# A change to a kernel

A Trainium2 kernel in raw Bass. Each change is traced through the code before it is run; then its result is given, and at the end why.

## The inputs

From the reference program:

~~~python
D_MODEL = 1024
BATCH = 1
SEQ = 2048
DEPTH = 1
CHUNK = 64
Q_BLOCK = 128
EPS = 1e-6
MLA_HEADS = 8
MLA_NOPE = 64
MLA_ROPE = 32
MLA_V = 64
MLA_QK = MLA_NOPE + MLA_ROPE
Q_LORA = 768
KV_LORA = 256
ROPE_THETA = 10000.0
MLA_WIDTH = MLA_HEADS * MLA_V
HG_HEADS = 8
HG_DK = 64
HG_DV = 64
HG_KEY_WIDTH = HG_HEADS * HG_DK
HG_WIDTH = HG_HEADS * HG_DV
HG_BLOCK = 32
N_BRANCH = 2
IN_SPLITS = (Q_LORA, KV_LORA, MLA_ROPE, MLA_WIDTH,
             HG_KEY_WIDTH, HG_KEY_WIDTH, HG_WIDTH, HG_WIDTH,
             N_BRANCH * D_MODEL)
D_IN = sum(IN_SPLITS)
kernel_name = "hybrid_mla_hgrn2_gated_merge"
_drawn_inputs = setup_inputs
def setup_inputs(seed: int = 0) -> dict:
    key = jax.random.key(seed)
    ks = jax.random.split(key, 14)
    def nrm(k, shape, fan_in):
        return jax.random.normal(k, shape, jnp.float32) * (fan_in ** -0.5)
    def gain(k, shape):
        return 1.0 + 0.02 * jax.random.normal(k, shape, jnp.float32)
    return {
        "x": jax.random.normal(ks[0], (BATCH, SEQ, D_MODEL), jnp.float32),
        "g_pre": gain(ks[1], (DEPTH, D_MODEL)),
        "w_in": nrm(ks[2], (DEPTH, D_MODEL, D_IN), D_MODEL),
        "b_gate": 0.01 * jax.random.normal(ks[3], (DEPTH, N_BRANCH * D_MODEL), jnp.float32),
        "g_q": gain(ks[4], (DEPTH, Q_LORA)),
        "w_uq": nrm(ks[5], (DEPTH, Q_LORA, MLA_HEADS * MLA_QK), Q_LORA),
        "g_kv": gain(ks[6], (DEPTH, KV_LORA)),
        "w_ukv": nrm(ks[7], (DEPTH, KV_LORA, MLA_HEADS * (MLA_NOPE + MLA_V)), KV_LORA),
        "lb_logits": 0.1 * jax.random.normal(ks[8], (DEPTH + 1, HG_KEY_WIDTH), jnp.float32),
        "g_hgrn": gain(ks[9], (DEPTH, HG_DV)),
        "w_branch_a": nrm(ks[10], (DEPTH, MLA_WIDTH, D_MODEL), MLA_WIDTH),
        "w_branch_b": nrm(ks[11], (DEPTH, HG_WIDTH, D_MODEL), HG_WIDTH),
        "w_out": nrm(ks[12], (DEPTH, D_MODEL, D_MODEL), D_MODEL),
        "g_post": gain(ks[13], (DEPTH, D_MODEL)),
    }
def setup_inputs(seed=0):
    import zlib
    import numpy as np
    out = dict(_drawn_inputs(seed))
    spreads = {}
    factors = {'b_gate': 8.0, 'g_q': 8.0, 'g_kv': 8.0, 'g_hgrn': 3.768, 'g_post': 3.88}
    for name, (base, spread) in spreads.items():
        noise = np.random.default_rng([zlib.crc32(name.encode()), seed]).standard_normal(out[name].shape)
        drawn = base * np.exp(spread * noise) if base else spread * noise
        out[name] = __import__('jax').numpy.asarray(drawn.astype(out[name].dtype))
    for name, factor in factors.items():
        out[name] = (out[name] * factor).astype(out[name].dtype)
    return out
~~~

## The kernel

This version passes the check below. Parts that the changes do not touch are left out, as marked.

~~~python
import numpy as np
import concourse.bass as bass
from concourse import mybir
from contextlib import ExitStack
from collections import namedtuple
F32 = mybir.dt.float32
F32R = mybir.dt.float32r
ALU = mybir.AluOpType
ACT = mybir.ActivationFunctionType
AX = mybir.AxisListType
ds = bass.ds
P = 128
S = 2048
D = 1024
KD = D // P
TT = S // P
BLK = 512
NB = S // BLK
TPB = BLK // P
EPS = 1e-6
HEADS = 8
NOPE, ROPE, VD = 64, 32, 64
QK = NOPE + ROPE
Q_LORA, KV_LORA = 768, 256
KQ, KKV = Q_LORA // P, KV_LORA // P
# ... lines 26 to 33 left out
W = HEADS * VD
# ... lines 35 to 43 left out
N_LORA = KQ + KKV
T_HQ = N_LORA
T_HF = T_HQ + KW
T_PE = T_HF + KW
T_ML = T_PE + 1
# ... lines 49 to 55 stand in the diff
    pe.matmul(out, a_hi, b_lo, start=False, stop=False)
    return pe.matmul(out, a_lo, b_hi, start=False, stop=last)
def clear_semaphores(nc, sems):
# ... lines 59 to 61 left out
def input_projection(nc, hT_hi, hT_lo, shared, x, g_pre, w_in, b_gate, lb_logits, g_hgrn, ident_d, causal_d,
                     projT, gateTok, hgTok):
    sems = []
    with ExitStack() as ctx:
        def sb(name, shape, dt=F32):
            return ctx.enter_context(nc.sbuf_tensor(name, shape, dt))
        def sem(name):
            sems.append(nc.alloc_semaphore(name))
# ... lines 70 to 82 left out
        rstd = sb("rstd", [P, TT])
        bank = ctx.enter_context(nc.psum_tensor("bankA", [P, 8, BLK], F32))
        const_in = sem("const_in")
        const_set = sem("const_set")
# ... lines 87 to 89 left out
        std_ready = sem("std_ready")
# ... lines 91 to 109 left out
        v_hi = sem("v_hi")
# ... lines 111 to 391 left out
class Shared:
    def __init__(self, nc, ctx):
        def sb(name, shape, dt=F32):
            return ctx.enter_context(nc.sbuf_tensor("shared_" + name, shape, dt))
# ... lines 396 to 402 left out
        self.bias = small[:, 0:2 * KD]
# ... lines 404 to 414 left out
class Small:
    def __init__(self, nc, ctx):
        def sb(name, shape, dt=F32):
            return ctx.enter_context(nc.sbuf_tensor("small_" + name, shape, dt))
        self.ident = sb("ident", [P, P])
        self.fold = sb("fold", [P, VD])
        self.early_q = sb("early_q", [P, P], F32R)
        self.late_k = sb("late_k", [P, P], F32R)
        self.mask_raw = sb("mask_raw", [P, 2, P])
        self.chunk_min = sb("chunk_min", [P, 2, NB])
        self.least = sb("least", [P, 2])
        self.sums = sb("sums", [P, NB, TPB, 2])
        self.total = sb("total", [P, TPB])
        self.inv = sb("inv", [P, TPB])
def merge_logits_and_recurrence(nc, hT_hi, hT_lo, shared, w_in, projT, hgTok, oB):
# ... lines 430 to 435 left out
    with ExitStack() as ctx:
        def sb(name, shape, dt=F32):
            return ctx.enter_context(nc.sbuf_tensor("d_" + name, shape, dt))
# ... lines 439 to 463 left out
        ident, causal, bias, gain, lb, span = shared.ident, shared.causal, shared.bias, shared.gain, shared.lb, shared.span
        inside = sb("inside", [P, BLK], mybir.dt.bfloat16)
        eps = sb("eps", [P, 1])
        bank = ctx.enter_context(nc.psum_tensor("bankD", [P, 8, BLK], F32))
        B_SCORE, B_TURN, B_UPD = 2, (4, 7), 5
        const_set = sem("const_set")
# ... lines 470 to 515 left out
        sq_ready = sem("sq_ready")
# ... lines 517 to 527 left out
        def is_first(n):
            return isinstance(n, int) and n == 0
        with nc.Block() as block:
# ... lines 531 to 791 left out
            def _(pe):
# ... lines 793 to 851 left out
                with pe.Fori(0, UNITS) as n:
                    for g in range(NB * KD):
# ... lines 854 to 875 left out
                        elif j == NB - 1 and k == KD // 2 - 1:
                            last.then_inc(half_used, 1)
    clear_semaphores(nc, sems)
PE_ROWS, ROT_ROWS = slice(NOPE, QK), slice(QK, P)
def latent_projections(nc, small, projT, g_q, g_kv, w_uq, w_ukv, rope_d, ident_d, qnT, qpT, knT, kpT, vTok):
# ... lines 881 to 886 stand in the diff
    X1, X2, X_END = W, W + P, W + 2 * P
    KV, Q = 0, 1
    NORMS = ((KV, 0), (KV, 1), (KV, 2), (Q, 0), (KV, 3), (Q, 1), (Q, 2), (Q, 3))
    NORM_AT = {norm: n for n, norm in enumerate(NORMS)}
    TILES = (tuple(range(KQ, N_LORA)), tuple(range(KQ)))
    N_WKV, N_WQ = 2 * KKV, 3 * KQ
    sems = []
    with ExitStack() as ctx:
        def sb(name, shape, dt=F32):
            return ctx.enter_context(nc.sbuf_tensor("b_" + name, shape, dt))
        def sem(name):
            sems.append(nc.alloc_semaphore("b_" + name))
# ... lines 899 to 901 left out
        wk_hi = sb("wk_hi", [P, KKV, W], F32R)
        wk_lo = sb("wk_lo", [P, KKV, W], F32R)
        wv_hi = sb("wv_hi", [P, KKV, W], F32R)
        wv_lo = sb("wv_lo", [P, KKV, W], F32R)
        out = sb("out", [P, OUTS, 2, BLK], F32R)
        turned = sb("turned", [P, TURNED, BLK])
        cross = sb("cross", [P, 2, BLK])
# ... lines 909 to 916 stand in the diff
        k_cs = sb("k_cs", [NB * HALF_ROPE, 2, BLK])
        k_t = sb("k_t", [NB * HALF_ROPE, 2, BLK])
# ... lines 919 to 926 left out
        rstd = sb("rstd", [P, 2, TT])
        bank = ctx.enter_context(nc.psum_tensor("bankB", [P, 8, BLK], F32))
        const_in = sem("const_in")
        const_set = sem("const_set")
# ... lines 931 to 937 left out
        sq_ready = sem("sq_ready")
        sq_added = sem("sq_added")
        c_hi_ready = sem("c_hi_ready")
        c_ready = [sem("ckv_ready"), sem("cq_ready")]
        sums_done = sem("sums_done")
        std_ready = sem("std_ready")
# ... lines 944 to 948 left out
        turned_ready = sem("turned_ready")
# ... lines 950 to 952 left out
        v_hi = sem("v_hi")
# ... lines 954 to 957 left out
        k_hi = sem("k_hi")
        k_lo = sem("k_lo")
# ... lines 960 to 965 stand in the diff
            return slice(blk * BLK, (blk + 1) * BLK)
        wkv_v = wkv_raw[:].rearrange("p k (h n) -> p k h n", n=P)
        wq_v = wq_raw[:].rearrange("p k (h n) -> p k h n", n=QK)
        def per_head(ap, n):
            return ap.rearrange("p (h n) -> p h n", n=n)
        KV_PARTS = [(hi[:, k], lo[:, k], wkv_v[:, k, :, n0:n0 + NOPE], NOPE, KQ + k)
                    for hi, lo, n0 in ((wk_hi, wk_lo, 0), (wv_hi, wv_lo, NOPE)) for k in range(KKV)]
# ... lines 973 to 998 left out
        for blk in (1, 2):
# ... lines 1000 to 1002 left out
        PREPARED_AT = {c: n for n, c in enumerate(PREPARED)}
        BLOCKS = [(KV, blk) for blk in range(NB)] + [(Q, blk) for blk in range(NB)]
        EVICTIONS = (KV_EV, Q_EV)
        def banks_read(pe):
            pe.wait_ge(turned_ready, turn_use(Q, NB - 1, Q_EV - 1) + 1)
            pe.wait_ge(rs_ready, len(NORMS))
            pe.wait_ge(std_ready, len(NORMS))
# ... lines 1010 to 1016 stand in the diff
                    for h in range(HEADS):
                        sp.dma_start(cos_sin[h * HALF_ROPE:(h + 1) * HALF_ROPE, part],
                                     rope_d[row:row + HALF_ROPE, block_cols(blk)]).then_inc(cs_in, 16)
            def load_k():
                for blk in range(NB):
                    to, cols = slice(blk * HALF_ROPE, (blk + 1) * HALF_ROPE), block_cols(blk)
                    for part, row in ((0, NOPE), (1, QK + HALF_ROPE)):
                        rows = slice(NOPE + part * HALF_ROPE, NOPE + (part + 1) * HALF_ROPE)
# ... lines 1025 to 1032 left out
            def store(g, blk, i):
# ... lines 1034 to 1038 left out
                for part in range(2):
                    src = out[:, e % OUTS, part].bitcast(F32)
# ... lines 1041 to 1050 left out
            def stored_up_to(n):
                for slot, s in enumerate(stored):
                    sp.wait_ge(s, 32 * ((n - slot + OUTS - 1) // OUTS))
# ... lines 1054 to 1064 left out
            for g, blk in BLOCKS:
                for i in range(EVICTIONS[g]):
                    if g == KV and i == KV_EV - 2 and blk + 2 < NB:
                        sp.wait_ge(prod_done, number(KV, blk + 1, 0))
                        load_c(blk + 2, KV)
                    if g == Q and i == X_AT and blk + 2 < NB:
                        sp.wait_ge(prod_done, number(Q, blk + 1, 0))
                        load_c(blk + 2, Q)
# ... lines 1073 to 1082 stand in the diff
                        attend.load_first_keys(sp)
                    if (g, blk, i) == (Q, 1, X_AT):
                        sp.wait_ge(k_stored, 16 * 4 * NB)
                        attend.load_first_shared_key(sp)
# ... lines 1087 to 1098 left out
        def gpsimd(pool):
            pool.memset(eps[:], EPS).then_inc(const_set, 1)
            pool.memset(ones[:], 1.0).then_inc(const_set, 1)
            def split_out(g, blk, i):
                e, use = number(g, blk, i), turn_use(g, blk, i)
                pool.wait_ge(out_hi, use + 1)
                pool.tensor_tensor(out[:, e % OUTS, 1], turned[:, use % TURNED], out[:, e % OUTS, 0].bitcast(F32), ALU.subtract)\
                    .then_inc(out_lo, 1)
# ... lines 1107 to 1113 stand in the diff
                act.activation(per_head(hi, n), raw, ACT.Copy, scale=gain[:, k:k + 1]).then_inc(w_hi_ready, 1)
            def prepare(g, blk, m):
                tile, n, u = TILES[g][m], PREPARED_AT[g, blk, m], blk % 2
                act.wait_ge(c_in[u][g], blk // 2 * 16 + 16)
                if m == 0:
                    if blk > 0:
                        act.wait_ge(sums_done, NORM_AT[g, blk - 1] + 1)
                    dst = acc[:, g]
                else:
# ... lines 1123 to 1132 stand in the diff
                cols = slice(blk * TPB, (blk + 1) * TPB)
                act.activation(std[:, g, cols], bank[:, B_SUMS, n * TPB:(n + 1) * TPB], ACT.Sqrt, bias=eps[:, 0:1],
                               scale=1.0 / (KV_LORA, Q_LORA)[g]).then_inc(std_ready, 1)
            def take_spread(g, blk):
# ... lines 1137 to 1142 left out
                act.activation(rs[:, g], bank[:, B_SPREAD], ACT.Copy, scale=(1.0, -SCALE)[g]).then_inc(rs_ready, 1)
            def evict(g, blk, i):
                e = number(g, blk, i)
                if e >= OUTS:
                    act.wait_ge(stored[e % OUTS], e // OUTS * 32)
                if g == KV and i >= V_AT:
# ... lines 1149 to 1155 stand in the diff
                    act.activation(out[:, e % OUTS, 0], turned[:, use % TURNED], ACT.Copy).then_inc(out_hi, 1)
            def round_shared_key(y):
# ... lines 1158 to 1160 left out
                act.activation(k_out[:, 0], k_t[:, 0], ACT.Copy).then_inc(k_hi, 1)
            act.wait_ge(const_in, 48)
# ... lines 1163 to 1170 left out
            for g, blk in BLOCKS:
                if g == KV or blk > 0:
                    take_spread(g, blk)
                for i in range(EVICTIONS[g]):
                    evict(g, blk, i)
                    for job in BESIDE.get((g, blk, i), ()):
                        if job[0] == "c":
                            prepare(*job[1:])
                        else:
# ... lines 1180 to 1185 stand in the diff
                        take_spread(Q, 0)
                    if g == Q and blk == 0 and i in (1, 3):
                        round_shared_key(i // 2)
                if g == KV and blk + 1 < NB:
                    root(KV, blk + 1)
                if (g, blk) == (KV, NB - 1):
# ... lines 1192 to 1198 stand in the diff
                dve.wait_ge(w_hi_ready, m + 1)
                dve.scalar_tensor_tensor(per_head(lo, n), raw, gain[:, k:k + 1], per_head(hi, n).bitcast(F32),
                                         ALU.mult, ALU.subtract).then_inc(w_ready, 1)
            def prepare(g, blk, m):
                tile, n, u = TILES[g][m], PREPARED_AT[g, blk, m], blk % 2
                dve.wait_ge(sq_ready, n + 1)
                if n > 0:
                    dve.wait_ge(sq_added, n)
                if m == 0:
                    dve.sem_inc(sq_added, 1)
# ... lines 1209 to 1215 stand in the diff
                dve.wait_ge(std_ready, NORM_AT[g, blk] + 1)
                dve.reciprocal(rstd[:, g, cols], std[:, g, cols]).then_inc(rstd_ready, 1)
            def scaled_table(blk):
                dve.wait_ge(cs_in, 16 * 2 * HEADS * (blk + 1))
                dve.wait_ge(rs_ready, NORM_AT[Q, blk] + 1)
                for part in range(2):
                    dve.tensor_tensor(cs_q[:, part], cos_sin[:, part], rs[:, Q], ALU.mult).then_inc(cs_ready, 1)
            def turn_free(use):
                if use >= TURNED:
                    dve.wait_ge(out_lo, use - TURNED + 1)
            def scale(g, blk, i):
                e, use = number(g, blk, i), turn_use(g, blk, i)
# ... lines 1228 to 1244 stand in the diff
                turn_free(u1)
                dve.tensor_tensor(y1, x1, cs_q[:, 0], ALU.mult).then_inc(cross_ready, 1)
                dve.tensor_tensor(cross[:, 1], x1, cs_q[:, 1], ALU.mult).then_inc(cross_ready, 1)
                dve.wait_ge(prod_done, e2 + 1)
                dve.tensor_tensor(cross[:, 0], x2, cs_q[:, 1], ALU.mult).then_inc(cross_ready, 1)
                turn_free(u2)
                dve.tensor_tensor(y2, x2, cs_q[:, 0], ALU.mult).then_inc(cross_ready, 1)
# ... lines 1252 to 1273 left out
            for g, blk in BLOCKS:
                for i in range(EVICTIONS[g]):
                    if g == KV and i >= V_AT:
# ... lines 1277 to 1283 stand in the diff
                        if job[0] == "c":
                            prepare(*job[1:])
# ... lines 1286 to 1294 left out
                    inverse(KV, blk + 1)
                if (g, blk) == (KV, NB - 1):
# ... lines 1297 to 1303 stand in the diff
                n = NORM_AT[g, blk]
                pe.wait_ge(sq_added, PREPARED_AT[g, blk, len(TILES[g]) - 1] + 1)
                if n > 0:
                    pe.wait_ge(std_ready, n)
                for t in range(TPB):
                    last = pe.matmul(bank[:, B_SUMS, n * TPB + t:n * TPB + t + 1], acc[:, g, t * P:(t + 1) * P], ones[:],
                                     start=True, stop=True)
                last.then_inc(sums_done, 1)
            def spread(g, blk):
# ... lines 1313 to 1316 left out
                for t in range(TPB):
                    at = blk * TPB + t
# ... lines 1319 to 1321 left out
            def bank_read(e):
                g = KV if e < Q_FIRST else Q
                blk, i = (e - number(g, 0, 0)) // EVICTIONS[g], (e - number(g, 0, 0)) % EVICTIONS[g]
                if g == KV and i >= V_AT:
                    pe.wait_ge(v_lo, blk * TPB + i - V_AT + 1)
                elif i < X_AT:
                    pe.wait_ge(turned_ready, turn_use(g, blk, i) + 1)
                else:
                    pe.wait_ge(cross_ready, blk * 4 + 2 * (i - X_AT + 1))
# ... lines 1331 to 1334 left out
            for g, blk in BLOCKS:
                u = blk % 2
                for i in range(EVICTIONS[g]):
                    e = number(g, blk, i)
                    if i == 0:
                        pe.wait_ge(c_ready[g], (blk + 1) * len(TILES[g]))
                        if blk == 0:
# ... lines 1342 to 1364 stand in the diff
TURN_RING = 3
LED = 2 * TPB + 1
# ... lines 1367 to 1371 left out
    for row in [*range(LED, TT), *range(LED)]:
# ... lines 1373 to 1381 left out
def attention(nc, small, latent, qnT, qpT, knT, kpT, vTok, ident_d, oA):
    STEPS = attention_schedule()
    CHUNK_AT, CHUNKS = {}, 0
    PIECE_AT, PIECES = {}, 0
    TURN_AT, TURNS = {}, 0
    TILE_AT, TILES = {}, 0
# ... lines 1388 to 1391 left out
        for piece in range(i // (2 * TPB) + 1):
# ... lines 1393 to 1402 left out
    def s_bank(i, c):
        b, r = i // TPB, i % TPB
        return (c + (r if b == 0 else 2 * (r % 2) if b == 1 else 3 * r if b == 2 else 0)) % 4
    def chunks_of(i, piece):
        b = i // TPB
        cut = min(1 if s_bank(i, 0) == 3 else 2, b + 1)
        return (0, cut) if piece == 0 else (cut, b + 1)
    def pieces_before(i, c):
        need = 0
        for (t, piece), at in PIECE_AT.items():
            if t < i:
                used = {s_bank(t, x) for x in range(*chunks_of(t, piece))}
                if s_bank(i, c) in used:
                    need = max(need, at + 1)
        return need or PIECE_AT[TT - 1, s_bank(i, c) // 2] + 1 - PIECES
    def width(i, c):
        return BLK if c < i // TPB else (i % TPB + 1) * P
    sems = []
    with ExitStack() as ctx:
        def sb(name, shape, dt=F32):
            return ctx.enter_context(nc.sbuf_tensor(name, shape, dt))
        def sem(name):
            sems.append(nc.alloc_semaphore("c_" + name))
            return sems[-1]
        RING = 6
        k_sb, v_sb, q_sb = [], [], []
# ... lines 1429 to 1432 left out
        probs = [sb(f"probs{b}", [P, TPB, (b + 1) * BLK]) for b in range(NB)]
# ... lines 1434 to 1436 left out
        ident, fold, early_q, late_k, mask_raw = small.ident, small.fold, small.early_q, small.late_k, small.mask_raw
        chunk_min, least, sums, total, inv = small.chunk_min, small.least, small.sums, small.total, small.inv
        turn_first = ctx.enter_context(nc.psum_tensor("turn_first", [P, BLK], F32))
        o_acc = ctx.enter_context(nc.psum_tensor("o_acc", [P, BLK], F32))
        scores = ctx.enter_context(nc.psum_tensor("scores", [P, 4, BLK], F32))
        turn_rest = ctx.enter_context(nc.psum_tensor("turn_rest", [P, 2, BLK], F32))
        turn = [turn_first[:], turn_rest[:, 0], turn_rest[:, 1]]
        const_in = sem("const_in")
        const_set = sem("const_set")
        mask_set = sem("mask_set")
        first_k = sem("first_k")
        first_v = sem("first_v")
        first_q = [sem(f"first_q{blk}") for blk in range(NB)]
        head_in = [sem("head_in0"), sem("head_in1")]
        head_done = sem("head_done")
        qk_done = sem("qk_done")
        chunk_min_done = sem("chunk_min_done")
        least_ready = sem("least_ready")
        exp_done = sem("exp_done")
        turned = sem("turned")
# ... lines 1457 to 1462 left out
        o_ready = sem("o_ready")
        o_stored = [sem("o_stored0"), sem("o_stored1")]
        def is_first(h):
            return isinstance(h, int) and h == 0
        def load_first_keys(sp):
            for part in range(2):
                sp.dma_start(k_sb[0][0:NOPE, part].bitcast(F32), knT[0, part, 0:NOPE]).then_inc(first_k, 16)
            sp.dma_start(v_sb[0][:].bitcast(F32), vTok[0]).then_inc(first_v, 16)
        def load_first_shared_key(sp):
            for part in range(2):
                sp.dma_start(k_sb[0][PE_ROWS, part].bitcast(F32), kpT[part]).then_inc(first_k, 16)
        def load_first_queries(sp, blk):
            cols = slice(blk * BLK, (blk + 1) * BLK)
# ... lines 1476 to 1480 left out
        def first_counts(act, dve, pe):
            if act is not None:
                act.sem_inc(exp_done, 1)
                act.sem_inc(o_copied, 1)
            if dve is not None:
                dve.sem_inc(turn_read, 1)
                for s in o_stored:
# ... lines 1488 to 1493 stand in the diff
            for part in range(2):
                sp.dma_start(k_sb[1][PE_ROWS, part].bitcast(F32), kpT[part]).then_inc(head_in[1], 16)
            def load_head(i, u):
                for part in range(2):
                    sp.dma_start(q_sb[u][0:NOPE, part].bitcast(F32),
                                 qnT[ds(i, 1), part, u * NOPE:(u + 1) * NOPE].rearrange("o p n -> (o p) n"))\
                      .then_inc(head_in[u], 16)
                    for y in range(2):
                        sp.dma_start(q_sb[u][NOPE + y * (ROPE // 2):NOPE + (y + 1) * (ROPE // 2), part].bitcast(F32),
# ... lines 1503 to 1524 left out
        def masks(pool):
# ... lines 1526 to 1528 left out
            pool.memset(mask_raw[0:1, 1, CHUNK:P], MASKED).then_inc(mask_set, 1)
            pool.wait_ge(mask_set, 3)
# ... lines 1531 to 1549 stand in the diff
                at = TILE_AT[tile]
                act.wait_ge(turned, h * TURNS + (TURN_AT[tile] + 1))
                act.wait_ge(pv_done, h * TILES + (at + 2))
                act.activation(pT[:, at % RING, 0, r0 * P:], turn[TURN_AT[tile] % TURN_RING][:, r0 * P:], ACT.Copy)\
                   .then_inc(hi_ready, 1)
            act.wait_ge(latent.k_stored, 16 * 4 * NB)
            def head(h, more):
                for i, tiles, done, o_block in STEPS:
                    row_of = h + 1 if i is not None and i < LED else h
                    if done is not None:
                        act.wait_ge(pv_done, h * TILES + (TILE_AT[done, TPB * (done + 1) - 1] + RING + 2))
                        if done > 0:
                            act.wait_ge(turned, h * TURNS + (TURN_AT["o", done - 1] + 1))
                        act.activation(oT[:], o_acc[:], ACT.Copy).then_inc(o_copied, 1)
# ... lines 1564 to 1596 stand in the diff
                at = TILE_AT[tile]
                dve.wait_ge(hi_ready, h * TILES + (at + 1))
                dve.tensor_tensor(pT[:, at % RING, 1, r0 * P:], turn[TURN_AT[tile] % TURN_RING][:, r0 * P:],
                                  pT[:, at % RING, 0, r0 * P:].bitcast(F32), ALU.subtract).then_inc(turn_read, 1)
# ... lines 1601 to 1608 left out
            def outputs(h, b):
                at = TURN_AT["o", b]
                n = h * NB + (b + 1)
                dve.wait_ge(inv_ready, n)
                dve.wait_ge(turned, h * TURNS + (at + 1))
                dve.wait_ge(o_stored[b % 2], h * 32 + (b // 2 * 16 + 16))
                dve.tensor_tensor(o_out[:, b % 2], turn[at % TURN_RING][:, 0:TPB * VD].rearrange("p (t n) -> p t n", n=VD),
                                  inv[:].unsqueeze(2).to_broadcast([P, TPB, VD]), ALU.mult).then_inc(o_ready, 1)
                dve.wait_ge(o_ready, n)
                dve.sem_inc(turn_read, 1)
# ... lines 1619 to 1652 stand in the diff
                if at < 3:
                    pe.wait_ge(turn_read, h * TURNS + 1)
                else:
                    pe.wait_ge(turn_read, h * TURNS + (at - 1))
# ... lines 1657 to 1662 left out
            def values(h, tile, u):
                b, j = tile
                r0 = max(0, j - TPB * b)
                at = TILE_AT[tile]
                pe.wait_ge(turn_read, h * TURNS + (TURN_AT[tile] + 2))
                if j == 0:
                    pe.wait_ge(o_copied, h * NB + (b + 1))
                dst = o_acc[:, r0 * P:]
                end = TPB * (b + 1) - 1
# ... lines 1672 to 1681 stand in the diff
                for i, tiles, done, o_block in STEPS:
                    if not tiles:
                        for tile in before:
# ... lines 1685 to 1698 stand in the diff
                    for tile in tiles[:TURN_RING]:
                        transposes(h, tile)
                    for tile in before:
# ... lines 1702 to 1705 left out
                    before = tiles
                    if o_block is not None:
                        at = TURN_AT["o", o_block]
                        pe.wait_ge(o_copied, h * NB + (o_block + 2))
                        pe.wait_ge(turn_read, h * TURNS + (at - 1))
                        for r in range(TPB):
                            last = pe.matmul(turn[at % TURN_RING][:, r * VD:(r + 1) * VD], oT[:, r * P:(r + 1) * P], fold[:], start=r == 0,
                                             stop=r == TPB - 1, skip_group_check=True)
                        last.then_inc(turned, 1)
# ... lines 1715 to 1725 stand in the diff
                    head(pair, u, True)
            for u in range(2):
# ... lines 1728 to 1734 stand in the diff
        latent_sems, latent = latent_projections(nc, small, projT, g_q, g_kv, w_uq, w_ukv, rope_d, ident_d, qnT, qpT, knT, kpT, vTok)
        attend_sems, attend = attention(nc, small, latent, qnT, qpT, knT, kpT, vTok, ident_d, oA)
    with nc.Block() as block:
        @block.sync
        def _(sp):
            latent.sync(sp, attend)
            attend.sync(sp)
        @block.gpsimd
        def _(pool):
            attend.masks(pool)
            latent.gpsimd(pool)
# ... lines 1746 to 1762 stand in the diff
    sems = []
    with ExitStack() as ctx:
        def sb(name, shape, dt=F32):
            return ctx.enter_context(nc.sbuf_tensor("e_" + name, shape, dt))
        def sem(name):
            sems.append(nc.alloc_semaphore("e_" + name))
# ... lines 1769 to 1775 left out
        with nc.sbuf_tensor("e_first_in", [P, 2 * TPB, 2, BLK], F32) as first_in:
# ... lines 1777 to 1792 left out
        rstd = sb("rstd", [P, 1])
        bank = ctx.enter_context(nc.psum_tensor("bankE", [P, 8, BLK], F32))
        B_TURN = 4
        const_in = sem("const_in")
        const_set = sem("const_set")
# ... lines 1798 to 1808 left out
        turned = sem("turned")
# ... lines 1810 to 1821 left out
        std_ready = sem("std_ready")
# ... lines 1823 to 1827 left out
        Q = 2 * TPB
# ... lines 1829 to 1832 left out
        def is_first(blk):
            return isinstance(blk, int) and blk == 0
# ... lines 1835 to 2074 left out
def hybrid_mla_hgrn2_gated_merge(nc, x, g_pre, w_in, b_gate, g_q, w_uq, g_kv, w_ukv, lb_logits, g_hgrn,
                                 w_branch_a, w_branch_b, w_out, g_post, ident, rope, causal, result):
    def scratch(name, *shape):
        return nc.dram_tensor(name, shape, F32).ap()
# ... lines 2079 to 2100 left out
    half = ROPE // 2
# ... lines 2102 to 2107 left out
def kernel(**inputs):
# ... lines 2109 to 2117 left out
    for name, a in data.items():
        arrays[f"in_{name}_dram"] = np.ascontiguousarray(a)
        args.append(nc.dram_tensor(f"in_{name}_dram", a.shape, mybir.dt.from_np(a.dtype), kind="ExternalInput").ap())
    args.append(nc.dram_tensor("out_0_dram", (S, D), F32, kind="ExternalOutput").ap())
# ... lines 2122 to 2124 left out
~~~

## The check

Each version is built for the chip and then run in the instruction-level simulator with its race detector on. The run must end, and the outputs must be finite and agree with the reference within bounds. A version can fail by a data race, a semaphore race, a deadlock, NaN or inf, wrong values, a read of memory that it has not written, or a refusal by the build. The simulator fills memory that was never written with NaN and refuses most reads of bytes that still belong to an earlier tile.

## Change 1, to the kernel above

~~~diff
--- before.py
+++ after.py
@@ -49,7 +49,7 @@
 N_FM = T_ML + 2 * KD
 SEG_COLS = (C_HI, C_GA, C_GB)
 Latent = namedtuple("Latent", "sync gpsimd scalar vector tensor k_stored banks_read")
-Attend = namedtuple("Attend", "sync masks scalar vector tensor load_first_keys load_first_shared_key load_first_queries first_counts")
+Attend = namedtuple("Attend", "sync masks scalar vector tensor load_first_keys load_first_shared_key load_first_queries first_counts first_scores first_minima first_exponentials")
 def three_products(pe, out, a, b, first, last):
     (a_hi, a_lo), (b_hi, b_lo) = a, b
     pe.matmul(out, a_hi, b_hi, start=first, stop=False)
@@ -881,6 +881,8 @@
     V_AT, KV_EV = PAIRS, PAIRS + TPB
     X_AT, Q_EV = PAIRS, PAIRS + 2
     Q_FIRST, E_END = NB * KV_EV, NB * (KV_EV + Q_EV)
+    E_LAST = E_END - Q_EV
+    ROWS_BESIDE = {(1, NB - 1, i): rows for i, rows in enumerate(((0, 1), (2, 3), (4, 5), (6,), (7,), (8,)))}
     RING, OUTS, TURNED = 6, 4, 3
     B_SPREAD, B_SUMS = 6, 7
     HALF_ROPE = ROPE // 2
@@ -909,8 +911,10 @@
         cos_sin = sb("cos_sin", [P, 2, BLK])
         cs_q = sb("cs_q", [P, 2, BLK])
         rs = sb("rs", [P, 2, BLK])
-        c_hi = sb("c_hi", [P, 2, N_LORA, BLK], F32R)
-        c_lo = sb("c_lo", [P, 2, N_LORA, BLK], F32R)
+        c_hi, c_lo = [], []
+        for u in range(2):
+            c_hi.append(sb(f"c_hi{u}", [P, N_LORA, BLK], F32R))
+            c_lo.append(sb(f"c_lo{u}", [P, N_LORA, BLK], F32R))
         wq_hi = sb("wq_hi", [P, KQ, X_END], F32R)
         wq_lo = sb("wq_lo", [P, KQ, X_END], F32R)
         k_x = sb("k_x", [NB * HALF_ROPE, 2, BLK])
@@ -960,6 +964,8 @@
         k_stored = sem("k_stored")
         def number(g, blk, i):
             return blk * KV_EV + i if g == KV else Q_FIRST + blk * Q_EV + i
+        def bank_of(e):
+            return e % RING if e < E_LAST else (0, 1, B_SUMS)[(e - E_LAST) % 3]
         def turn_use(g, blk, i):
             return blk * PAIRS + i if g == KV else NB * PAIRS + blk * Q_EV + i
         def block_cols(blk):
@@ -1010,7 +1016,7 @@
         def sync(sp, attend):
             def load_c(blk, g):
                 first, end = TILES[g][0], TILES[g][-1] + 1
-                sp.dma_start(c_lo[:, blk % 2, first:end].bitcast(F32),
+                sp.dma_start(c_lo[blk % 2][:, first:end].bitcast(F32),
                              projT[first:end, :, block_cols(blk)].rearrange("k p n -> p k n")).then_inc(c_in[blk % 2][g], 16)
             def load_cs(blk):
                 for part, row in ((0, NOPE), (1, QK + HALF_ROPE)):
@@ -1073,10 +1079,10 @@
                     store(g, blk, i)
                     if (g, blk, i) == (Q, 0, 2):
                         store_k(0)
-                    if g == Q and blk > 0 and i == X_AT + 1:
-                        stored_up_to(number(Q, blk, X_AT))
+                    if g == Q and blk > 0 and i == 1:
+                        stored_up_to(number(Q, blk, 0))
                         attend.load_first_queries(sp, blk - 1)
-                    if (g, blk, i) == (Q, 1, 1):
+                    if (g, blk, i) == (Q, 1, 2):
                         sp.wait_ge(w_ready, len(W_PARTS))
                         sp.wait_ge(prod_done, Q_FIRST)
                         stored_up_to(Q_FIRST)
@@ -1107,7 +1113,7 @@
             for g, blk in BLOCKS:
                 for i in range(V_AT if g == KV else Q_EV):
                     split_out(g, blk, i)
-        def scalar(act):
+        def scalar(act, attend):
             act.wait_ge(const_set, 2)
             def round_weights(m):
                 hi, lo, raw, n, k = W_PARTS[m]
@@ -1123,10 +1129,10 @@
                     dst = sq[:, n % 2]
                     if n >= 2:
                         act.wait_ge(sq_added, n - 1)
-                act.activation(dst, c_lo[:, u, tile].bitcast(F32), ACT.Square).then_inc(sq_ready, 1)
+                act.activation(dst, c_lo[u][:, tile].bitcast(F32), ACT.Square).then_inc(sq_ready, 1)
                 if blk >= 2:
                     act.wait_ge(prod_done, number(g, blk - 1, 0))
-                act.activation(c_hi[:, u, tile], c_lo[:, u, tile].bitcast(F32), ACT.Copy).then_inc(c_hi_ready, 1)
+                act.activation(c_hi[u][:, tile], c_lo[u][:, tile].bitcast(F32), ACT.Copy).then_inc(c_hi_ready, 1)
             def root(g, blk):
                 n = NORM_AT[g, blk]
                 act.wait_ge(sums_done, n + 1)
@@ -1149,7 +1155,7 @@
                     t = blk * TPB + i - V_AT
                     act.wait_ge(prod_done, e + 1)
                     act.activation(out[:, e % OUTS].rearrange("p a (h c n) -> p (a h) c n", c=2, n=VD)[:, :, 0],
-                                   per_head(bank[:, e % RING], VD), ACT.Copy, scale=rstd[:, KV, t:t + 1]).then_inc(v_hi, 1)
+                                   per_head(bank[:, bank_of(e)], VD), ACT.Copy, scale=rstd[:, KV, t:t + 1]).then_inc(v_hi, 1)
                 else:
                     use = turn_use(g, blk, i)
                     act.wait_ge(turned_ready, use + 1)
@@ -1180,6 +1186,8 @@
                             if job[1] == 0:
                                 act.wait_ge(wq_in, 16)
                             round_weights(N_WKV + job[1])
+                    for row in ROWS_BESIDE.get((g, blk, i), ()):
+                        attend.first_exponentials(act, row)
                     if (g, blk, i) == (KV, 2, 5):
                         root(Q, 0)
                     if (g, blk, i) == (KV, 2, 7):
@@ -1192,7 +1200,7 @@
                     root(Q, 1)
                 if g == Q and 0 < blk < NB - 1:
                     root(Q, blk + 1)
-        def vector(dve):
+        def vector(dve, attend):
             dve.wait_ge(const_in, 48)
             def split_weights(m):
                 hi, lo, raw, n, k = W_PARTS[m]
@@ -1209,7 +1217,7 @@
                 else:
                     dve.tensor_tensor(acc[:, g], acc[:, g], sq[:, n % 2], ALU.add).then_inc(sq_added, 1)
                 dve.wait_ge(c_hi_ready, n + 1)
-                dve.tensor_tensor(c_lo[:, u, tile], c_lo[:, u, tile].bitcast(F32), c_hi[:, u, tile].bitcast(F32), ALU.subtract)\
+                dve.tensor_tensor(c_lo[u][:, tile], c_lo[u][:, tile].bitcast(F32), c_hi[u][:, tile].bitcast(F32), ALU.subtract)\
                    .then_inc(c_ready[g], 1)
             def inverse(g, blk):
                 cols = slice(blk * TPB, (blk + 1) * TPB)
@@ -1228,17 +1236,17 @@
                 dve.wait_ge(prod_done, e + 1)
                 dve.wait_ge(rs_ready, NORM_AT[g, blk] + 1)
                 turn_free(use)
-                dve.tensor_tensor(turned[:, use % TURNED], bank[:, e % RING], rs[:, g], ALU.mult).then_inc(turned_ready, 1)
+                dve.tensor_tensor(turned[:, use % TURNED], bank[:, bank_of(e)], rs[:, g], ALU.mult).then_inc(turned_ready, 1)
             def split_value(blk, i):
                 e, t = number(KV, blk, i), blk * TPB + i - V_AT
                 dve.wait_ge(v_hi, t + 1)
                 o = out[:, e % OUTS].rearrange("p a (h c n) -> p (a h) c n", c=2, n=VD)
-                dve.scalar_tensor_tensor(o[:, :, 1], per_head(bank[:, e % RING], VD), rstd[:, KV, t:t + 1],
+                dve.scalar_tensor_tensor(o[:, :, 1], per_head(bank[:, bank_of(e)], VD), rstd[:, KV, t:t + 1],
                                          o[:, :, 0].bitcast(F32), ALU.mult, ALU.subtract).then_inc(v_lo, 1)
             def rotate(blk):
                 e1, e2 = number(Q, blk, X_AT), number(Q, blk, X_AT + 1)
                 u1, u2 = turn_use(Q, blk, X_AT), turn_use(Q, blk, X_AT + 1)
-                x1, x2 = bank[:, e1 % RING], bank[:, e2 % RING]
+                x1, x2 = bank[:, bank_of(e1)], bank[:, bank_of(e2)]
                 y1, y2 = turned[:, u1 % TURNED], turned[:, u2 % TURNED]
                 dve.wait_ge(cs_ready, blk * 2 + 2)
                 dve.wait_ge(prod_done, e1 + 1)
@@ -1277,7 +1285,9 @@
                         split_value(blk, i)
                     elif i < X_AT:
                         scale(g, blk, i)
-                    elif i == X_AT:
+                    for row in ROWS_BESIDE.get((g, blk, i), ()):
+                        attend.first_minima(dve, row)
+                    if g == Q and i == X_AT:
                         scaled_table(blk)
                         rotate(blk)
                     for job in BESIDE.get((g, blk, i), ()):
@@ -1297,7 +1307,7 @@
                     inverse(Q, 1)
                 if g == Q and 0 < blk < NB - 1:
                     inverse(Q, blk + 1)
-        def tensor(pe):
+        def tensor(pe, attend):
             pe.wait_ge(const_in, 48)
             pe.wait_ge(const_set, 2)
             def sums(g, blk):
@@ -1342,23 +1352,30 @@
                             pe.wait_ge(w_ready, KKV if g == KV else N_WKV + N_WQ)
                     if (g, blk, i) == (KV, 0, V_AT):
                         pe.wait_ge(w_ready, N_WKV)
-                    if e >= RING:
-                        bank_read(e - RING)
-                    dst, depth = bank[:, e % RING], len(TILES[g])
+                    users = [x for x in range(e) if bank_of(x) == bank_of(e)]
+                    if users:
+                        bank_read(users[-1])
+                    elif bank_of(e) == B_SUMS:
+                        pe.wait_ge(std_ready, len(NORMS))
+                    dst, depth = bank[:, bank_of(e)], len(TILES[g])
                     for k, tile in enumerate(TILES[g]):
                         of = slice(i % V_AT * P, (i % V_AT + 1) * P) if g == KV else slice(i * P, (i + 1) * P)
                         if g == KV and i < V_AT:
-                            a, b = (wk_hi[:, k, of], wk_lo[:, k, of]), (c_hi[:, u, tile], c_lo[:, u, tile])
+                            a, b = (wk_hi[:, k, of], wk_lo[:, k, of]), (c_hi[u][:, tile], c_lo[u][:, tile])
                         elif g == KV:
-                            a, b = (c_hi[:, u, tile, of], c_lo[:, u, tile, of]), (wv_hi[:, k], wv_lo[:, k])
+                            a, b = (c_hi[u][:, tile, of], c_lo[u][:, tile, of]), (wv_hi[:, k], wv_lo[:, k])
                         else:
-                            a, b = (wq_hi[:, k, of], wq_lo[:, k, of]), (c_hi[:, u, tile], c_lo[:, u, tile])
+                            a, b = (wq_hi[:, k, of], wq_lo[:, k, of]), (c_hi[u][:, tile], c_lo[u][:, tile])
                         last = three_products(pe, dst, a, b, k == 0, k == depth - 1)
                     last.then_inc(prod_done, 1)
                     if (g, blk, i) in SUMS_AFTER:
                         sums(*SUMS_AFTER[g, blk, i])
                     if (g, blk, i) in SPREAD_AFTER:
                         spread(*SPREAD_AFTER[g, blk, i])
+                    if (g, blk, i) == (Q, NB - 1, 0):
+                        pe.wait_ge(turned_ready, turn_use(Q, NB - 2, X_AT - 1) + 1)
+                    for row in ROWS_BESIDE.get((g, blk, i), ()):
+                        attend.first_scores(pe, row)
     return sems, Latent(sync=sync, gpsimd=gpsimd, scalar=scalar, vector=vector, tensor=tensor,
                         k_stored=k_stored, banks_read=banks_read)
 AHEAD = 2
@@ -1488,6 +1505,61 @@
                     dve.sem_inc(s, 16)
             if pe is not None:
                 pe.sem_inc(pv_done, 1 + RING)
+        def queries(pe, h, i, u):
+            b, r = i // TPB, i % TPB
+            rows = slice(i * P, (i + 1) * P)
+            q = q_sb[u][0:QK, 0, rows], q_sb[u][0:QK, 1, rows]
+            for c in range(b + 1):
+                n = width(i, c)
+                cols = slice(c * BLK, c * BLK + n)
+                dst = scores[:, s_bank(i, c), 0:n]
+                if not is_first(h) or pieces_before(i, c) > 0:
+                    pe.wait_ge(exp_done, h * PIECES + (pieces_before(i, c) + 1))
+                diagonal = c == b
+                last = three_products(pe, dst, q, (k_sb[u][0:QK, 0, cols], k_sb[u][0:QK, 1, cols]), True, not diagonal)
+                if diagonal:
+                    last = pe.matmul(dst[:, n - P:n], early_q[:], late_k[:], start=False, stop=True)
+                last.then_inc(qk_done, 1)
+        def minima(dve, h, i):
+            b = i // TPB
+            if not is_first(h) or i >= 2:
+                dve.wait_ge(least_ready, h * TT + (i - 1))
+            for c in range(b + 1):
+                dve.wait_ge(qk_done, h * CHUNKS + (CHUNK_AT[i, c] + 1))
+                dve.tensor_reduce(chunk_min[:, i % 2, c:c + 1], scores[:, s_bank(i, c), 0:width(i, c)], AX.X, ALU.min)\
+                   .then_inc(chunk_min_done, 1)
+            dve.wait_ge(chunk_min_done, h * CHUNKS + (CHUNK_AT[i, b] + 1))
+            if not is_first(h) or i >= 2:
+                before = (i - 2) % TT
+                at = PIECE_AT[before, before // (2 * TPB)] - (PIECES if i < 2 else 0)
+                dve.wait_ge(exp_done, h * PIECES + (at + 2))
+            dve.tensor_reduce(least[:, i % 2:i % 2 + 1], chunk_min[:, i % 2, 0:b + 1], AX.X, ALU.min).then_inc(least_ready, 1)
+        def exponentials(act, h, i, piece):
+            b, r = i // TPB, i % TPB
+            first, end = chunks_of(i, piece)
+            n = min(end * BLK, (i + 1) * P) - first * BLK
+            bank = s_bank(i, first)
+            src = scores[:].rearrange("p b n -> p (b n)")[:, bank * BLK:bank * BLK + n]
+            if piece == 0:
+                act.wait_ge(least_ready, h * TT + (i + 1))
+                if r == 0 and i < LED and not is_first(h):
+                    act.wait_ge(turned, h * TURNS + (TURN_AT[b, TPB * (b + 1) - 1] + 1 - TURNS))
+            act.activation(probs[b][:, r, first * BLK:first * BLK + n], src, ACT.Exp,
+                           bias=least[:, i % 2:i % 2 + 1], scale=-1.0,
+                           accum_out=sums[:, b, r, piece:piece + 1]).then_inc(exp_done, 1)
+        def first_scores(pe, i):
+            if i == 0:
+                pe.wait_ge(const_in, 32)
+                pe.wait_ge(const_set, 2)
+                pe.wait_ge(first_k, 64)
+            if i % TPB == 0:
+                pe.wait_ge(first_q[i // TPB], 96)
+            queries(pe, 0, i, 0)
+        def first_minima(dve, i):
+            minima(dve, 0, i)
+        def first_exponentials(act, i):
+            for piece in range(i // (2 * TPB) + 1):
+                exponentials(act, 0, i, piece)
         def sync(sp):
             for half in range(2):
                 sp.dma_start(fold[half * VD:(half + 1) * VD, :], ident_d[0:VD, 0:VD]).then_inc(const_in, 16)
@@ -1531,19 +1603,6 @@
             pool.tensor_scalar(early_q[:], mask_raw[:, 0], 1.0, None, ALU.mult).then_inc(const_set, 1)
             pool.tensor_scalar(late_k[:], mask_raw[:, 1], 1.0, None, ALU.mult).then_inc(const_set, 1)
         def scalar(act):
-            def exponentials(h, i, piece):
-                b, r = i // TPB, i % TPB
-                first, end = chunks_of(i, piece)
-                n = min(end * BLK, (i + 1) * P) - first * BLK
-                bank = s_bank(i, first)
-                src = scores[:].rearrange("p b n -> p (b n)")[:, bank * BLK:bank * BLK + n]
-                if piece == 0:
-                    act.wait_ge(least_ready, h * TT + (i + 1))
-                    if r == 0 and i < LED and not is_first(h):
-                        act.wait_ge(turned, h * TURNS + (TURN_AT[b, TPB * (b + 1) - 1] + 1 - TURNS))
-                act.activation(probs[b][:, r, first * BLK:first * BLK + n], src, ACT.Exp,
-                               bias=least[:, i % 2:i % 2 + 1], scale=-1.0,
-                               accum_out=sums[:, b, r, piece:piece + 1]).then_inc(exp_done, 1)
             def hi_part(h, tile):
                 b, j = tile
                 r0 = max(0, j - TPB * b)
@@ -1564,33 +1623,15 @@
                     for tile in tiles[:AHEAD]:
                         hi_part(h, tile)
                     if i is not None and (more or i >= LED):
-                        exponentials(row_of, i, 0)
+                        exponentials(act, row_of, i, 0)
                     for tile in tiles[AHEAD:]:
                         hi_part(h, tile)
                     if i is not None and i >= 2 * TPB and (more or i >= LED):
-                        exponentials(row_of, i, 1)
-            for i in range(LED):
-                exponentials(0, i, 0)
-                if i >= 2 * TPB:
-                    exponentials(0, i, 1)
+                        exponentials(act, row_of, i, 1)
             with act.Fori(0, HEADS - 1) as h:
                 head(h, True)
             head(HEADS - 1, False)
         def vector(dve):
-            def minima(h, i):
-                b = i // TPB
-                if not is_first(h) or i >= 2:
-                    dve.wait_ge(least_ready, h * TT + (i - 1))
-                for c in range(b + 1):
-                    dve.wait_ge(qk_done, h * CHUNKS + (CHUNK_AT[i, c] + 1))
-                    dve.tensor_reduce(chunk_min[:, i % 2, c:c + 1], scores[:, s_bank(i, c), 0:width(i, c)], AX.X, ALU.min)\
-                       .then_inc(chunk_min_done, 1)
-                dve.wait_ge(chunk_min_done, h * CHUNKS + (CHUNK_AT[i, b] + 1))
-                if not is_first(h) or i >= 2:
-                    before = (i - 2) % TT
-                    at = PIECE_AT[before, before // (2 * TPB)] - (PIECES if i < 2 else 0)
-                    dve.wait_ge(exp_done, h * PIECES + (at + 2))
-                dve.tensor_reduce(least[:, i % 2:i % 2 + 1], chunk_min[:, i % 2, 0:b + 1], AX.X, ALU.min).then_inc(least_ready, 1)
             def lo_part(h, tile):
                 b, j = tile
                 r0 = max(0, j - TPB * b)
@@ -1619,34 +1660,17 @@
             def head(h, more):
                 for i, tiles, done, o_block in STEPS:
                     if i is not None and (more or i >= LED):
-                        minima(h + 1 if i < LED else h, i)
+                        minima(dve, h + 1 if i < LED else h, i)
                     for tile in tiles:
                         lo_part(h, tile)
                     if done is not None:
                         inverse(h, done)
                     if o_block is not None:
                         outputs(h, o_block)
-            for i in range(LED):
-                minima(0, i)
             with dve.Fori(0, HEADS - 1) as h:
                 head(h, True)
             head(HEADS - 1, False)
         def tensor(pe):
-            def queries(h, i, u):
-                b, r = i // TPB, i % TPB
-                rows = slice(i * P, (i + 1) * P)
-                q = q_sb[u][0:QK, 0, rows], q_sb[u][0:QK, 1, rows]
-                for c in range(b + 1):
-                    n = width(i, c)
-                    cols = slice(c * BLK, c * BLK + n)
-                    dst = scores[:, s_bank(i, c), 0:n]
-                    if not is_first(h) or pieces_before(i, c) > 0:
-                        pe.wait_ge(exp_done, h * PIECES + (pieces_before(i, c) + 1))
-                    diagonal = c == b
-                    last = three_products(pe, dst, q, (k_sb[u][0:QK, 0, cols], k_sb[u][0:QK, 1, cols]), True, not diagonal)
-                    if diagonal:
-                        last = pe.matmul(dst[:, n - P:n], early_q[:], late_k[:], start=False, stop=True)
-                    last.then_inc(qk_done, 1)
             def transposes(h, tile):
                 b, j = tile
                 at = TURN_AT[tile]
@@ -1672,10 +1696,7 @@
                 pe.matmul(dst, v_sb[u][:, j], pT[:, at % RING, 0, r0 * P:], start=j == 0, stop=False)
                 pe.matmul(dst, v_sb[u][:, j], pT[:, at % RING, 1, r0 * P:], start=False, stop=j == end)\
                   .then_inc(pv_done, 1)
-            pe.wait_ge(const_in, 32)
-            pe.wait_ge(const_set, 2)
             latent.banks_read(pe)
-            pe.wait_ge(first_k, 64)
             def head(pair, u, more):
                 h = pair * 2 + u
                 before = []
@@ -1685,14 +1706,16 @@
                             values(h, tile, u)
                         before = []
                     if i is not None and i >= LED:
-                        queries(h, i, u)
+                        if i == (NB - 1) * TPB:
+                            pe.wait_ge(first_q[NB - 1], 96)
+                        queries(pe, h, i, u)
                     elif i is not None and more:
                         if i == 0:
                             if u == 0:
                                 pe.wait_ge(head_in[1], pair * 144 + (144 + 32))
                             else:
                                 pe.wait_ge(head_in[0], pair * 144 + 144)
-                        queries(h + 1, i, 1 - u)
+                        queries(pe, h + 1, i, 1 - u)
                     for tile in before:
                         if tile[0] == done:
                             values(h, tile, u)
@@ -1715,11 +1738,6 @@
                         if o_block == NB - 1:
                             pe.wait_ge(turned, h * TURNS + TURNS)
                             pe.sem_inc(head_done, 1)
-            for i in range(LED):
-                if i % TPB == 0:
-                    pe.wait_ge(first_q[i // TPB], 96)
-                queries(0, i, 0)
-            pe.wait_ge(first_q[NB - 1], 96)
             pe.wait_ge(first_v, 16)
             with pe.Fori(0, PAIRS - 1) as pair:
                 for u in range(2):
@@ -1728,7 +1746,8 @@
                 head(PAIRS - 1, u, u == 0)
     return sems, Attend(sync=sync, masks=masks, scalar=scalar, vector=vector, tensor=tensor,
                         load_first_keys=load_first_keys, load_first_shared_key=load_first_shared_key,
-                        load_first_queries=load_first_queries, first_counts=first_counts)
+                        load_first_queries=load_first_queries, first_counts=first_counts,
+                        first_scores=first_scores, first_minima=first_minima, first_exponentials=first_exponentials)
 def latent_and_attention(nc, projT, g_q, g_kv, w_uq, w_ukv, rope_d, ident_d, qnT, qpT, knT, kpT, vTok, oA):
     with ExitStack() as ctx:
         small = Small(nc, ctx)
@@ -1746,17 +1765,17 @@
         @block.scalar
         def _(act):
             attend.first_counts(act, None, None)
-            latent.scalar(act)
+            latent.scalar(act, attend)
             attend.scalar(act)
         @block.vector
         def _(dve):
             attend.first_counts(None, dve, None)
-            latent.vector(dve)
+            latent.vector(dve, attend)
             attend.vector(dve)
         @block.tensor
         def _(pe):
             attend.first_counts(None, None, pe)
-            latent.tensor(pe)
+            latent.tensor(pe, attend)
             attend.tensor(pe)
     clear_semaphores(nc, latent_sems + attend_sems)
 def merge_and_output(nc, x, oA, oB, gateTok, projT, w_branch_a, w_branch_b, w_out, g_post, ident_d, result):
~~~

### Trace

1. The hunks in order.
 - `Attend` gains three names.
 - Constants `E_LAST` and `ROWS_BESIDE` are added.
 - `c_hi`/`c_lo` become per-`u` lists.
 - `bank_of` replaces `e % RING`.
 - Latent `sync`: first queries move to `i == 1`, first keys to `(Q, 1, 2)`.
 - Latent scalar, vector and tensor take `attend` and call `first_exponentials`, `first_minima` and `first_scores` at the `ROWS_BESIDE` slots.
 - Tensor: the bank wait is now computed from `users`, plus a `std_ready` wait for bank 7 and a `turned_ready` wait at `(Q, NB-1, 0)`.
 - `queries`, `minima` and `exponentials` are hoisted, and the prologues of 9 rows are removed from attention.
 - The waits on `const_in`, `const_set`, `first_k` and `first_q` move.
 - The `Block` bodies pass `attend`.

2. Numbers. `PAIRS` is not printed where it is set. Four head pairs of 128 columns give `W` = 512, so V_AT = X_AT = 4, KV_EV = 8, Q_EV = 6, Q_FIRST = 32, E_END = 56, E_LAST = 50. The rows beside block (Q, 3) are 0,1 | 2,3 | 4,5 | 6 | 7 | 8, which are the 9 rows of LED = 9.

3. PSUM banks. Entries 50..55 map to banks 0, 1, 7, 0, 1, 7. Attention's allocation order gives bank 0 `turn_first`, bank 1 `o_acc`, banks 2-5 `scores`, banks 6-7 `turn_rest`. Does a score matmul meet an unread projection bank? Block (Q, 2) is e = 44..49 in banks 2, 3, 4, 5, 0, 1. Banks 2-5 are read by `scale`, and `pe.wait_ge(turned_ready, turn_use(Q, NB - 2, X_AT - 1) + 1)` asks for 16+12+3+1 = 32, the end of those reads. This pair is ordered.

4. Reuse of banks 0, 1 and 7.
 - e = 50 waits on user 48: `cross_ready` 10, after both reads of x1.
 - e = 51 waits on user 49: `cross_ready` 12.
 - e = 52 has no earlier user of bank 7 and waits `std_ready` 8. The eighth root is `root(Q, 3)`, issued by ACT after block (Q, 2), so it does not depend on block 3.
 - e = 53, 54 and 55 wait on `turned_ready` for 50, 51 and 52.
 
 `rotate` reads banks 1 and 7 through `bank_of`, matching the writers.

5. SBUF overlay. Does an early `probs` write land on live latent data? Some allocation lines are left out, so the addresses are an estimate.
 - Attention: k 16 KiB, v 8 KiB and q 16 KiB, twice, ends at 80 KiB. `probs0` is then 80-88, `probs1` 88-104, and row 8 writes 1152 columns from 104, up to 108.5.
 - Latent: raw weights, wk/wv, `out`, `turned`, `cross`, `cos_sin`, `cs_q` and `rs` also sum to 80. `c_hi[0]` and `c_lo[0]` fill 80-112.
 
 Block (Q, 3) uses u = 1, beyond 112. The readers of u = 0 end with product 49, and the exponentials wait `least_ready`, behind `qk_done`, issued on PE after product 50. TensorE matmuls complete in program order, as the Trainium skill's TensorE page states. The split of the lists serves this, and no overlap shows.

6. Query loads at (Q, 1, 1). They now precede `sp.wait_ge(w_ready, ...)` and `sp.wait_ge(prod_done, Q_FIRST)`. Can they overwrite weights still read? `stored_up_to(38)` waits for the stores of e < 38. Each such value passed `prod_done` > 32 through DVE, ACT and Pool, and PE had already waited `w_ready` for `N_WKV + N_WQ`. The chain covers the old waits, given that `store` waits on its data (its wait lines are left out). For the shared slots, e = 38 enters slot 2 only after `act.wait_ge(stored[e % OUTS], e // OUTS * 32)`, so its increments cannot stand in for those of e = 34.

7. Keys and queries for the early rows. `first_k` reaches 64 through two key loads at (Q, 1, 2) and two shared-key loads at (Q, 1, 4). `first_q[0]` comes at (Q, 1, 1), `first_q[1]` at (Q, 2, 1), `first_q[2]` at (Q, 3, 1). Row 8 runs after product 55, and the load for it needs only entries through 51. Taken alone, these waits can be met.

8. The other moved waits. `first_scores` at row 0 begins with `pe.wait_ge(const_in, 32)`. Who raises attention's `const_in`? The printed increments are in `attend.sync`: `for half in range(2): sp.dma_start(fold[...], ident_d[0:VD, 0:VD]).then_inc(const_in, 16)`, 2 × 16 = 32, exactly the awaited value. `const_set` 2 comes from `attend.masks`, which runs on Pool before `latent.gpsimd`, so it is available.

9. When does SP issue the fold loads? The sync body is `latent.sync(sp, attend)` followed by `attend.sync(sp)`. The loop in `latent.sync` runs over all of BLOCKS and calls `store(g, blk, i)` through (Q, 3, 5). SP reaches the fold loads only after it has issued the store of e = 55.

10. What does that store need? Its wait lines are left out, but the entry must have its low part: the product on PE, then `turned_ready`, `out_hi`, `out_lo`. Already at (Q, 3, 1) the store needs product 51.

11. PE order at (Q, 3, 0): product 50, the `turned_ready` ≥ 32 wait, then `first_scores(pe, 0)`, which waits `const_in` ≥ 32. Product 51 follows in the same stream. So PE waits for `const_in`, SP must first pass the store of entry 51, that entry waits for product 51, and PE cannot issue it. In the old code this wait stood in `attend.tensor`, after every product of `latent.tensor`, so SP could finish its stores. The move closes a cycle.

12. Could another source fill `const_in`? `first_counts` shows no increment of it in its printed lines, and Pool's masks use `mask_set` and `const_set`. The two fold halves make up the exact target. Latent's own `const_in` (`b_const_in`) is a different semaphore. ACT then stops on `least_ready`, DVE on `qk_done`, Pool on `out_hi` for entry 51.

13. The remaining places. `first_q[NB-1]` is now awaited at row 12 inside the head. Its load is issued by SP from lines left out, outside this cycle. Operands and engines of the hoisted helpers are unchanged.

14. Weighing. Banks, overlays and query loads close as far as the printed lines show. The cycle PE `const_in` → SP fold load → store of 51 → product 51 → PE holds on every schedule and is met at the first early row, before any score is computed. The forecast is a hang. The residual doubt is an unseen increment of `const_in`.

Verdict before the run: it deadlocks (chance of passing: 5 in 100).

### Result

The version deadlocked.

~~~text
DeadlockException: Deadlock detected!
simulate(): machine quiescent with 18 timeline(s) still parked — deadlock:
  core 0 I-4368: parked on SemWait { wait: SyncWait { sync_type: semaphore, id: 127, ant_name: Some("b_out_lo"), wait_mode: sem_ge_imm, wait_value: Some(36), wait_reg: None }, receive_overhead_ns: 0 }
  core 0 I-4682: parked on SemWait { wait: SyncWait { sync_type: semaphore, id: 126, ant_name: Some("b_out_hi"), wait_mode: sem_ge_imm, wait_value: Some(36), wait_reg: None }, receive_overhead_ns: 35 }
  core 0 I-5055: parked on SemWait { wait: SyncWait { sync_type: semaphore, id: 153, ant_name: Some("c_least_ready"), wait_mode: sem_ge_imm, wait_value: Some(1), wait_reg: None }, receive_overhead_ns: 8 }
  core 0 I-6073: parked on SemWait { wait: SyncWait { sync_type: semaphore, id: 151, ant_name: Some("c_qk_done"), wait_mode: sem_ge_imm, wait_value: Some(1), wait_reg: None }, receive_overhead_ns: 7 }
[cut]
~~~

## Trying a fix

Step 11 found this cycle. `b_out_lo` and `b_out_hi` at 36 are entry 51 (16 + 19 + 1), `c_least_ready` and `c_qk_done` at 1 are row 0. The cut message hides the PE line. Row 0 reads no `fold`, so its `const_in` wait belongs back in `attend.tensor`.

~~~diff
--- before.py
+++ after.py
@@ -1550,5 +1550,4 @@
         def first_scores(pe, i):
             if i == 0:
-                pe.wait_ge(const_in, 32)
                 pe.wait_ge(const_set, 2)
                 pe.wait_ge(first_k, 64)
@@ -1697,4 +1696,5 @@
                 pe.matmul(dst, v_sb[u][:, j], pT[:, at % RING, 1, r0 * P:], start=False, stop=j == end)\
                   .then_inc(pv_done, 1)
+            pe.wait_ge(const_in, 32)
             latent.banks_read(pe)
             def head(pair, u, more):
~~~

PE can pass row 0 and issue product 51, so SP reaches the `fold` loads; the restored wait still precedes the head's matmuls with `fold`. Scores keep `const_set`, `first_k` and `first_q`, whose sources come earlier. The minima and exponentials of rows 0 to 8 need only earlier slots. The main risk is hidden until now: early `probs` writes over latent tiles, whose addresses rest partly on left-out lines and were estimated with no slack at 80 KiB. Chance of passing: 80 in 100.

The patched version passed the check.

The pass confirms the cause: with the wait in `attend.tensor` again, SP passes its stores. The patch cures the cycle and adds no new order; the early rows stay beside block (Q, 3). The run was not made on a chip. The forecast's "need only earlier slots" is false: row 0's exponentials wait for `least_ready` 1, raised by its minima in the same slot. The estimated overlay addresses met no check failure but remain unseen.

## Why change 1 failed

A wait must not stand, on its own queue, before work that its increment depends on; the rule follows from the order of the code's two streams. Before the change PE met the `const_in` wait after all latent products, so SP could finish its stores and issue the loads. A chip would hang likewise, since the Trainium skill's page Debugging Trainium Hangs lists unsatisfiable semaphore waits as a cause (not run).

The trace in hindsight. The trace's forecast was right, with the right cause; steps 8 to 11 decided it. Step 12's parked states for ACT, DVE and Pool match the message. Step 6 is false in "Each such value passed `prod_done` > 32": only entries 32 to 37 do, and entry 31 waits for 32; the chain through those six still covers the old wait. Steps 5, 6, 10 and 13 rested partly on left-out lines; `b_out_lo` 36 in the message supports step 10's store wait. The doubt in step 14 about an unseen increment of `const_in` is settled by the hang together with the pass of the patched version, which moved only that wait.

To carry over. When a wait is moved earlier on one engine's queue, find every increment that feeds it and check that the queue issuing them does not first wait for work standing behind the moved wait.
